# A change to a kernel

A Trainium2 kernel in raw Bass. Each change is traced through the code before it is run; then its result is given, and at the end why.

## The inputs

From the reference program:

~~~python
D_MODEL = 1024
BATCH = 1
SEQ = 256
DEPTH = 2
GRID_W = 64
CTX_LEN = 256
N_BRANCH = 4
WA = 256
CONF_K = 31
NA_HEADS = 4
NA_HEAD_DIM = 64
WB = NA_HEADS * NA_HEAD_DIM
NA_WIN_ROWS = 8
NA_WIN_COLS = 16
ATTN_SCALE = NA_HEAD_DIM ** -0.5
WC = 256
SC_K = 3
WD = 256
HY_ORDER = 2
HY_SHORT_K = 3
HY_PE_BANDS = 16
HY_PE_DIM = 1 + 2 * HY_PE_BANDS
HY_FILT_HID = 64
HY_FAST_DECAY = 0.3
HY_SLOW_DECAY = 1.5
HY_DECAY_TARGET = 1e-2
D_FF = 2816
N_MOD = 9
LN_EPS = 1e-5
ALPHA = (2 * DEPTH) ** 0.25
BETA = (8 * DEPTH) ** -0.25
OFF_A = 0
OFF_Q = OFF_A + 2 * WA
OFF_K = OFF_Q + WB
OFF_V = OFF_K + WB
OFF_SB = OFF_V + WB
OFF_SC = OFF_SB + WC
OFF_SX = OFF_SC + WC
OFF_HV = OFF_SX + WC
OFF_G = OFF_HV + (1 + HY_ORDER) * WD
P_IN = OFF_G + N_BRANCH * D_MODEL
kernel_name = 'hybrid_conv_na_hyena_diffusion_block'
~~~

The reference program's inputs, by name, type and shape:

~~~text
x: float32 [1, 256, 1024]
c: float32 [1, 1024]
ctx: float32 [1, 256, 1024]
c_ctx: float32 [1024]
w_mod: float32 [2, 1024, 9216]
b_mod: float32 [2, 9216]
post_ln_g: float32 [2, 3, 1024]
post_ln_b: float32 [2, 3, 1024]
ffn_w_in: float32 [2, 2, 1024, 5632]
ffn_w_out: float32 [2, 2, 2816, 1024]
w_in: float32 [2, 1024, 6912]
b_in: float32 [2, 6912]
conf_dw_w: float32 [2, 31, 256]
conf_dw_b: float32 [2, 256]
conf_ln_g: float32 [2, 256]
conf_ln_b: float32 [2, 256]
conf_w_proj: float32 [2, 256, 1024]
na_rpb: float32 [2, 4, 15, 31]
na_w_proj: float32 [2, 256, 1024]
sc_conv_w: float32 [2, 3, 256]
sc_w_proj: float32 [2, 256, 1024]
hy_sconv_w: float32 [2, 3, 768]
hy_sconv_b: float32 [2, 768]
hy_w1: float32 [2, 33, 64]
hy_b1: float32 [2, 64]
hy_w2: float32 [2, 64, 64]
hy_b2: float32 [2, 64]
hy_freq: float32 [2, 2, 64]
hy_w3: float32 [2, 64, 1024]
hy_bias: float32 [2, 2, 256]
hy_w_proj: float32 [2, 256, 1024]
w_out: float32 [2, 1024, 1024]
b_out: float32 [2, 1024]
~~~

## The kernel

This version passes the check below. Parts that the changes do not touch are left out, as marked.

~~~python
import math
from contextlib import ExitStack
import numpy as np
import concourse.bass as bass
from concourse import mybir
F32 = mybir.dt.float32
F32R = mybir.dt.float32r
ACT = mybir.ActivationFunctionType
ALU = mybir.AluOpType
AX = mybir.AxisListType
P = 128
D = 1024
KD = D // P
SEQ = 256
TOK = 2 * SEQ
DEPTH = 2
D_FF = 2816
JF = D_FF // P
CHUNKS = (8, 8, 6)
N_MOD = 9
MODT = N_MOD * KD
# ... lines 22 to 28 left out
GRID_W = 64
# ... lines 30 to 52 left out
N_SUB = 2 * DEPTH
MOD_IN = ((4, 4, 4), (4, 4, 4), (4, 0, 0), (0, 0, 0))
# ... lines 55 to 70 stand in the diff
        at["win", l] = u
        u += N_WIN
        at["gate", l] = u
# ... lines 74 to 79 left out
    assert q == DEPTH * MODT
    return at, modq, proj, u
AT, MODQ, PROJ, UNITS = plan()
# ... lines 83 to 92 stand in the diff
        for cc, j in enumerate(CHUNKS):
            if (ff, "in", cc) == (f, kind, c):
                return n
            n += (j // 2) if MOD_IN[ff][cc] else 0
            if (ff, "out", cc) == (f, kind, c):
                return n
            n += 2 if MOD_OUT[ff][cc] else 0
def win_tokens(l, m):
    return TOK if l < DEPTH - 1 or 6 <= m < 10 else SEQ
def build(nc, a, out):
    ctx = ExitStack()
    with ctx:
        def sb(name, shape, dt=F32):
            return ctx.enter_context(nc.sbuf_tensor(name, shape, dt))
        def sem(name):
            return ctx.enter_context(nc.semaphore(name))
        X = sb("X", [P, KD, TOK])
        Y = sb("Y", [P, KD, TOK])
        Hh = sb("Hh", [P, KD, TOK], F32R)
        Hl = sb("Hl", [P, KD, TOK], F32R)
        with nc.sbuf_tensor("UWORK", [P, 2 * KD * TOK], F32) as Wk:
# ... lines 114 to 121 stand in the diff
        spec = sb("spec", [P, DEPTH, 2, 2, ORDER, WB])
        dft = sb("dft", [P, 4, 2, SEQ])
# ... lines 124 to 128 left out
        S4 = sb("S4", [P, KD, 4], F32R)
# ... lines 130 to 132 left out
        small = sb("small", [P, 64])
        E = sb("E", [P, 5248])
# ... lines 135 to 138 left out
        tt = [E[:, 2048:2560], E[:, 2560:3072]]
        sq = [E[:, 3072:3584], E[:, 3584:4096]]
# ... lines 141 to 184 left out
        bank = [ctx.enter_context(nc.psum_tensor(f"bank{i}", [P, 512], F32)) for i in range(8)]
        def col(l, name, i=0, rows=slice(0, P)):
            g, r = VROW[name]
            return vec[rows, l, g, r + i:r + i + 1]
        s_c = sem("s_c")
        s_const = sem("s_const")
        s_xin = sem("s_xin")
# ... lines 192 to 197 stand in the diff
        cols_done = sem("cols_done")
        s4hi = sem("s4hi")
# ... lines 200 to 217 left out
        silu_done = sem("silu_done")
        prod_done = sem("prod_done")
        u_hi = sem("u_hi")
        u_lo = sem("u_lo")
        out_evac = sem("out_evac")
# ... lines 223 to 275 left out
        def ffn_tok(f):
            return TOK if f < 3 else SEQ
        NLN = 6 * DEPTH
# ... lines 279 to 284 left out
        NST = 2 + 6 + 2
        NCV = 8
# ... lines 287 to 303 stand in the diff
                l = q // MODT
                return rows(a["w_mod"][l], (q % MODT + i) * P + it * step * P)
            def xload():
# ... lines 307 to 343 stand in the diff
                rpb = a["na_rpb"]
                for r in range(ROWS):
                    for h in range(HEADS):
                        off = ((l * HEADS + h) * RPB_R + WIN_ROWS - 1 - r) * RPB_C + WIN_COLS - 1 - (GRID_W - 1)
                        src = bass.AP(tensor=rpb.tensor, offset=rpb.offset + off,
                                      ap=[[1, GRID_W], [RPB_C, ROWS], [1, GRID_W]])
                        sp.dma_start(rtab[GRID_W * (r % 2):GRID_W * (r % 2 + 1), r // 2, h, :, :],
                                     src).then_inc(s_rtab, 16)
# ... lines 352 to 377 left out
        def _(pool):
# ... lines 379 to 436 left out
            def masks(l):
# ... lines 438 to 440 left out
                for q in range(2):
                    for half in range(2):
                        rows = slice(GRID_W * half, GRID_W * half + GRID_W)
# ... lines 444 to 477 left out
        def _(act):
            def hi(u, it=0, per=0):
                step = landed(u + per) - landed(u) if per else 0
# ... lines 481 to 492 stand in the diff
                                     ACT.Copy).then_inc(mrow_done, 1)
            act.wait_ge(turned, 1)
            nc.scalar.activation(cs, bank[2][:, 0:16], ACT.Silu).then_inc(cols_done, 1)
# ... lines 496 to 510 stand in the diff
                act.wait_ge(x_turned, k + 1)
                nc.scalar.activation(X[:, k, :], bank[4 + k % 2][:], ACT.Copy, scale=ALPHA).then_inc(x_tile, 1)
                act.wait_ge(x_tile, k + 1)
                if k >= 2:
                    act.wait_ge(acc_step, k - 1)
# ... lines 516 to 524 stand in the diff
            def stats(n):
                T = lnt(n)
                act.wait_ge(stat_mm, 2 * n + 1)
                nc.scalar.activation(mean[:, 0:T], bank[0][:, 0:T], ACT.Copy).then_inc(stat_cp, 1)
# ... lines 529 to 531 left out
            def apply_post(n):
                nonlocal n_x, n_acc
                T, l, i = lnt(n), n // 6, (n % 6) // 2
                last = n == NLN - 1
# ... lines 536 to 549 left out
            def apply_mod(n):
                nonlocal n_h
                T, l, i = lnt(n), n // 6, (n % 6) // 2
                act.wait_ge(mod_done, modbase((0, 1, 1, 2, 3, 3)[n // 2], "in", 0))
                for k in range(KD):
# ... lines 555 to 557 left out
                    for s in range(T // SEQ):
                        t = slice(s * SEQ, (s + 1) * SEQ)
                        q = l * MODT + 24 * i + k
                        nc.scalar.activation(sq[k % 2][:, t], tt[k % 2][:, t], ACT.Identity,
                                             bias=modv[:, q, s:s + 1], scale=modv[:, q + 8, s:s + 1])\
                            .then_inc(h_full, 1)
# ... lines 564 to 580 stand in the diff
                if m >= 2:
                    act.wait_ge(acc_step, n_acc + 2 * (m - 1))
                nc.scalar.activation(sq[m % 2][:, 0:T], X[:, m, 0:T], ACT.Square).then_inc(sq_tile, 1)
            def ffn(f):
# ... lines 585 to 617 stand in the diff
                    for i in range(2):
# ... lines 619 to 627 left out
            def branch_hi(l, b, src, S):
                nc.scalar.activation(Bh[:, b, :, 0:S * SEQ], src[:, :, 0:S * SEQ], ACT.Copy).then_inc(b_hi, 1)
            def mixer(l):
                S = streams(l)
                T = S * SEQ
                u0 = AT["win", l]
                for i, m in enumerate(WIN_ORDER):
# ... lines 635 to 638 left out
                    src = bank[i % 4]
# ... lines 640 to 727 left out
                with act.Fori(0, KD // 2) as it:
                    for d in range(2):
# ... lines 730 to 741 left out
                        nc.scalar.activation(Uh[:, bass.ds(it * 2 + d, 1), 0:T].rearrange("p o t -> p (o t)"),
                                             acc1[:, 0:T], ACT.Copy).then_inc(m_hi, 1)
                u0 = AT["wout", l]
                for m in range(KD):
                    act.wait_ge(unit_done, u0 + m + 1)
# ... lines 747 to 751 left out
            for l in range(DEPTH):
                for sub in range(3):
                    n = 6 * l + 2 * sub + 1
                    if sub == 1:
# ... lines 756 to 761 stand in the diff
                        stats(n + 1)
                        apply_mod(n + 1)
            for i in range(4):
                act.wait_ge(o_turn, i + 1)
                nc.scalar.activation(xrow[:, i // 2, (i % 2) * 512:(i % 2 + 1) * 512], bank[4 + i][:],
                                     ACT.Copy).then_inc(o_copy, 1)
        @block.vector
# ... lines 769 to 777 stand in the diff
            def mod_cols(q0, it, step, nbody, nm):
                dve.wait_ge(mcol_mm, nbody + 1 + it)
                V.tensor_tensor(modv[:, bass.ds(it * step + q0, nm), :],
                                bank[7][:, 0:2 * nm].rearrange("p (i s) -> p i s", s=2),
                                bmod2[:, bass.ds(it * step + q0, nm), :], ALU.add).then_inc(mod_done, 1)
            V.memset(gate[:], 0.0).then_inc(gate_rdy, 1)
            V.memset(small[:, 32:33], 0.0).then_inc(prod_done, FREE)
# ... lines 785 to 796 stand in the diff
                for s in range(2):
                    V.tensor_copy(bmod2[:, l * MODT:(l + 1) * MODT, s], vec[:, l, 0, 0:MODT]).then_inc(cols_fix, 1)
                    nfix += 1
            dve.wait_ge(cols_fix, nfix)
            for l in range(DEPTH):
                v = bmod2[:, l * MODT:(l + 1) * MODT, :].rearrange("p (i k) s -> p i (k s)", i=3)
                V.tensor_scalar(v[:, :, 16:32], v[:, :, 16:32], 1.0, None, ALU.add).then_inc(cols_fix, 1)
                for r in (0, 24):
                    w = vec[:, l, 1, r:r + (24 if l < DEPTH - 1 else 16)]
# ... lines 806 to 818 stand in the diff
                    def sine_arg(i):
                        b = col(l, ("hy_b1", "hy_b2")[i], 0, slice(0, FH))
                        fr = col(l, "hy_f", i, slice(0, FH))
                        dve.wait_ge(f_mm, FM * l + i + 1)
                        c = B + FS * i
                        V.tensor_scalar(farg, bank[i][0:FH, 0:SEQ], b, fr, ALU.add, ALU.mult).then_inc(f_v, 1)
                        dve.wait_ge(f_v, c + 1)
                        V.tensor_scalar(fk, farg, 1.0 / TWO_PI, ROUND, ALU.mult, ALU.add).then_inc(f_v, 1)
                        dve.wait_ge(f_v, c + 2)
                        V.tensor_scalar(fk, fk, ROUND, -PI_HI, ALU.subtract, ALU.mult).then_inc(f_v, 1)
                        dve.wait_ge(f_v, c + 3)
                        V.tensor_tensor(farg, farg, fk, ALU.add).then_inc(f_v, 1)
# ... lines 831 to 873 left out
            def apply_post(n):
                T = lnt(n)
                dve.wait_ge(stat_v, 4 * n + 4)
                for k in range(KD):
# ... lines 878 to 881 left out
                    V.tensor_tensor(tt[k % 2][:, 0:T], tt[k % 2][:, 0:T], nmr[:, 0:T],
                                    ALU.subtract).then_inc(t_sub, 1)
            def apply_mod(n):
                T = lnt(n)
                def low(k):
                    dve.wait_ge(h_hi, 4 * n + k + 1)
                    V.tensor_tensor(Hl[:, k, 0:T], sq[k % 2][:, 0:T], Hh[:, k, 0:T].bitcast(F32),
                                    ALU.subtract).then_inc(h_lo, 1)
                for k in range(KD):
                    if k >= 2:
                        low(k - 2)
# ... lines 893 to 917 stand in the diff
            def tail(n, m, u, y):
                T = lnt(n)
                l = n // 6
                dve.wait_ge(unit_done, u + 1)
                if y is None:
                    V.tensor_scalar(tt[m % 2][:, 0:T], bank[4 + m % 2][:, 0:T], col(l, "b_out", m), None,
                                    ALU.add).then_inc(out_evac, 1)
                else:
                    V.tensor_tensor(tt[m % 2][:, 0:T], bank[4 + m % 2][:, 0:T], y, ALU.add).then_inc(out_evac, 1)
                dve.wait_ge(out_evac, FREE + n_evac(n) + m + 1)
                for s in range(T // SEQ):
                    t = slice(s * SEQ, (s + 1) * SEQ)
                    i = V.scalar_tensor_tensor(out=X[:, m, t], in0=tt[m % 2][:, t], scalar=gate[:, m, s:s + 1],
                                               in1=X[:, m, t], op0=ALU.mult, op1=ALU.add)
                i.then_inc(resid, 1)
            def set_gate(n, mod_bodies):
# ... lines 934 to 938 left out
                V.tensor_scalar(gate[:], modv[:, q:q + 8, :], 1.0 if sub == 1 else 0.5, None,
                                ALU.mult).then_inc(gate_rdy, 1)
                dve.wait_ge(gate_rdy, n // 2 + 2)
            def ffn(f):
# ... lines 943 to 980 stand in the diff
                n = 6 * l + 3
# ... lines 982 to 988 left out
                def conf_tap(j):
                    nonlocal ct
                    for i in range(BT):
                        src = cpad[:, i, 0:S, j:j + SEQ]
# ... lines 993 to 1002 left out
                def hy_short(i):
# ... lines 1004 to 1006 left out
                    for j in range(3):
                        src = hvpad[:, i, 0:S, j:j + SEQ]
# ... lines 1009 to 1044 left out
                for j in range(3):
                    for i in range(BT):
                        dst = tmpa[:, i, 0:T].rearrange("p (s t) -> p s t", s=S)
                        src = scpad[:, i, 0:S, j:j + SEQ]
# ... lines 1049 to 1183 left out
            for l in range(DEPTH):
                for sub in range(3):
                    n = 6 * l + 2 * sub + 1
                    if sub == 1:
# ... lines 1188 to 1193 stand in the diff
                        stats(n + 1)
                        apply_mod(n + 1)
        @block.tensor
        def _(pe):
            T_ = nc.tensor
            def split3(o, k, s, xh, xl, first, last):
# ... lines 1200 to 1215 stand in the diff
                    pe.wait_ge(mod_done, nbody + it)
                for x in range(nm):
                    i = T_.matmul(bank[7][:, 2 * x:2 * x + 2], modrow[:, x, :], sel[:], start=True, stop=True)
                i.then_inc(mcol_mm, 1)
            pe.wait_ge(s_c, 48)
            T_.transpose(bank[2][:, 0:16], crow, ident[0:16, 0:16]).then_inc(turned, 1)
            pe.wait_ge(s_const, 16 * (5 + DEPTH * 19))
# ... lines 1223 to 1268 left out
            def stats_direct(n):
# ... lines 1270 to 1277 left out
                T_.matmul(bank[1][:, 0:T], invD, acc2[:, 0:T], start=True, stop=True).then_inc(stat_mm, 1)
            def stats_sums(n):
                T = lnt(n)
                pe.wait_ge(acc_step, 24 * (n // 2) + 8 + 15)
                T_.matmul(bank[0][:, 0:T], invD, acc1[:, 0:T], start=True, stop=True).then_inc(stat_mm, 1)
                pe.wait_ge(acc_step, 24 * (n // 2) + 8 + 16)
                T_.matmul(bank[1][:, 0:T], invD, acc2[:, 0:T], start=True, stop=True).then_inc(stat_mm, 1)
            def ffn(f):
                T = ffn_tok(f)
                l, s = f // 2, f % 2
# ... lines 1288 to 1309 stand in the diff
                            first_main = False
# ... lines 1311 to 1331 stand in the diff
                        if nm:
                            mod_turn(nb_, nm, it)
            def n_evac_pe(f, c):
                return 56 * (f // 2) + (32 if f % 2 else 0) + 8 * c
            def mixer(l):
                S = streams(l)
                T = S * SEQ
                n = 6 * l + 2
                u0 = AT["win", l]
# ... lines 1341 to 1351 stand in the diff
                            for k in range(KD):
                                T_.matmul(o, Hh[:, k, tk], wh[u % 2][:, k, :], start=(k == 0), stop=False)
                                T_.matmul(o, Hh[:, k, tk], wl[u % 2][:, k, :], start=False, stop=False)
# ... lines 1355 to 1360 stand in the diff
                                        k == KD - 1)
                    mm.then_inc(unit_done, 1)
# ... lines 1363 to 1450 left out
                        mm.then_inc(hy_i, 1)
                pe.wait_ge(b_lo, 4 * (l + 1))
# ... lines 1453 to 1460 stand in the diff
                    for d in range(2):
                        for i, b in enumerate((0, 1, None, 2, 3)):
                            u = u0 + 5 * d + i
                            if b is not None:
# ... lines 1465 to 1471 stand in the diff
                                    mm = split3(bank[b4][:, 0:T], 2 * b4 + k, u % 2, Bh[:, b4, k, 0:T],
                                                Bl[:, b4, k, 0:T], k == 0, k == BT - 1)
                            mm.then_inc(unit_done, 1)
                u0 = AT["wout", l]
                pe.wait_ge(m_lo, 8 * (l + 1))
# ... lines 1477 to 1484 stand in the diff
            filters()
            stats_direct(0)
            for l in range(DEPTH):
# ... lines 1488 to 1541 left out
~~~

## The check

Each version is built for the chip and then run in the instruction-level simulator with its race detector on. The run must end, and the outputs must be finite and agree with the reference within bounds. A version can fail by a data race, a semaphore race, a deadlock, NaN or inf, wrong values, a read of memory that it has not written, or a refusal by the build. The simulator fills memory that was never written with NaN and refuses most reads of bytes that still belong to an earlier tile.

## Change 1, to the kernel above

~~~diff
--- before.py
+++ after.py
@@ -55,16 +55,16 @@
 MOD_OUT = ((2, 2, 2), (2, 2, 2), (0, 0, 0), (0, 0, 0))
 MOD_FIRST = 16
 def plan():
-    u, q = MOD_FIRST, MOD_FIRST
-    at, modq, proj = {("pre",): 0}, {("pre",): 0}, set()
+    u, q = 0, MOD_FIRST
+    at, modq, proj = {}, {}, set()
     def ffn(f):
         nonlocal u, q
         for c, n in enumerate(CHUNKS):
             at["in", f, c], modq["in", f, c] = u, q
-            u += (n // 2) * (4 + MOD_IN[f][c])
+            u += (n // 2) * 4
             q += (n // 2) * MOD_IN[f][c]
             at["out", f, c], modq["out", f, c] = u, q
-            u += 2 * (4 + MOD_OUT[f][c])
+            u += KD
             q += 2 * MOD_OUT[f][c]
     for l in range(DEPTH):
         ffn(2 * l)
@@ -83,10 +83,16 @@
 def landed(u):
     return 16 * (u // 2 + 1) + 48 * sum(1 for x in PROJ if x % 2 == u % 2 and x <= u)
 def body_in(nmod):
-    mains = [("a", 0), ("g", 0), ("a", 1), ("g", 1)]
-    return [x for i, w in enumerate(mains) for x in ([("m", i)] if nmod else []) + [w]]
+    mains = [("a", 0, 0), ("g", 0, 1), ("a", 1, 2), ("g", 1, 3)]
+    return [x for i, w in enumerate(mains) for x in ([("m", i, i)] if nmod else []) + [w]]
 def body_out(nmod):
-    return [("m", 0), ("o", 0), ("o", 1), ("m", 1), ("o", 2), ("o", 3)] if nmod else [("o", i) for i in range(4)]
+    mains = [("o", i, i) for i in range(4)]
+    return [("m", 0, 0)] + mains[:2] + [("m", 1, 1)] + mains[2:] if nmod else mains
+def mod_last(f, kind, c):
+    later = [(k, cc) for cc in range(len(CHUNKS)) for k in ("in", "out") if (MOD_IN if k == "in" else MOD_OUT)[f][cc]]
+    return bool(later) and later[-1] == (kind, c)
+def mod_end(f):
+    return MODQ["in", f + 1, 0] if f + 1 < N_SUB else DEPTH * MODT
 def modbase(f, kind, c):
     n = MOD_FIRST // 4
     for ff in range(N_SUB):
@@ -114,8 +120,12 @@
             pass
         Uh = sb("Uh", [P, KD, TOK], F32R)
         Ul = sb("Ul", [P, KD, TOK], F32R)
+        with nc.sbuf_tensor("MWORK", [P, 2, KD, P], F32) as mraw:
+            pass
         Bh = sb("Bh", [P, 4, BT, TOK], F32R)
         Bl = sb("Bl", [P, 4, BT, TOK], F32R)
+        mwh = [Bh[:, 2 + s, :, :].rearrange("p i (k c) -> p (i k) c", c=P) for s in range(2)]
+        mwl = [Bl[:, s, :, :].rearrange("p i (k c) -> p (i k) c", c=P) for s in range(2)]
         raw = [sb(f"raw{s}", [P, KD, P]) for s in range(2)]
         wh = [sb(f"wh{s}", [P, KD, P], F32R) for s in range(2)]
         wl = [sb(f"wl{s}", [P, KD, P], F32R) for s in range(2)]
@@ -192,6 +202,10 @@
         w_landed = [sem(f"w_landed{s}") for s in range(2)]
         hi_done = sem("hi_done")
         lo_done = sem("lo_done")
+        m_landed = [sem(f"m_landed{s}") for s in range(2)]
+        mhi_done = sem("mhi_done")
+        mlo_done = sem("mlo_done")
+        munit_done = sem("munit_done")
         unit_done = sem("unit_done")
         zero_done = sem("zero_done")
         turned = sem("turned")
@@ -287,17 +301,23 @@
         AV0 = 24
         FREE = 2
         FREE_MIX = 4
+        FREE_LO = 4
         def mix_at(l, d):
             return FREE_MIX + 56 * l + 7 * d
         block = ctx.enter_context(nc.Block())
         @block.sync
         def _(sp):
             def unit(u, k, it, per, srcs):
-                if u >= 2:
-                    sp.wait_ge(lo_done, u - 1 + it * per)
-                    sp.nop(nofuse=True)
+                sp.wait_ge(lo_done, FREE_LO + 2 * (u - 1) + it * (2 * per))
+                sp.nop(nofuse=True)
                 for lo, n, src in srcs:
                     sp.dma_start(raw[u % 2][:, lo:lo + n, :], src).then_inc(w_landed[u % 2], 16)
+            def mod_unit(q, it, step, i):
+                n = q + i
+                if n >= 2:
+                    sp.wait_ge(mlo_done, n - 1 + it * step)
+                    sp.nop(nofuse=True)
+                sp.dma_start(mraw[:, n % 2, :, :], mod_src(q, it, step, i)).then_inc(m_landed[n % 2], 16)
             def rows(w, c0):
                 return w.rearrange("(k p) n -> p k n", p=P)[:, :, bass.ds(c0, P)]
             def mod_src(q, it, step, i):
@@ -307,37 +327,38 @@
                 for t in range(2):
                     sp.dma_start(xrow[:, t, :], a["x"][0, t * P:(t + 1) * P, :]).then_inc(s_xin, 16)
                     sp.dma_start(xrow[:, 2 + t, :], a["ctx"][0, t * P:(t + 1) * P, :]).then_inc(s_xin, 16)
-            for i in range(2):
-                unit(i, KD, 0, 0, [(0, KD, mod_src(0, 0, 0, i))])
-            xload()
-            unit(2, KD, 0, 0, [(0, KD, mod_src(0, 0, 0, 2))])
-            unit(3, KD, 0, 0, [(0, KD, mod_src(0, 0, 0, 3))])
+            for i in range(4):
+                mod_unit(0, 0, 0, i)
+                if i == 1:
+                    xload()
             with sp.Fori(0, MOD_FIRST // 4 - 1) as it:
                 for i in range(4):
-                    unit(4 + i, KD, it, 4, [(0, KD, mod_src(4, it, 4, i))])
+                    mod_unit(4, it, 4, i)
             def ffn(f):
                 l, s = f // 2, f % 2
+                if f in (1, 2):
+                    sp.wait_ge(unit_done, AT["wout", 0])
                 j0 = 0
                 for c, n in enumerate(CHUNKS):
                     u0, q0 = AT["in", f, c], MODQ["in", f, c]
                     body = body_in(MOD_IN[f][c])
                     with sp.Fori(0, n // 2) as it:
-                        for i, (kind, x) in enumerate(body):
+                        for kind, x, i in body:
                             if kind == "m":
-                                src = mod_src(q0, it, 4, x)
+                                mod_unit(q0, it, 4, x)
                             else:
                                 src = rows(a["ffn_w_in"][l, s],
                                            (D_FF if kind == "g" else 0) + (j0 + x) * P + it * 2 * P)
-                            unit(u0 + i, KD, it, len(body), [(0, KD, src)])
+                                unit(u0 + i, KD, it, 4, [(0, KD, src)])
                     u0, q0 = AT["out", f, c], MODQ["out", f, c]
                     body = body_out(MOD_OUT[f][c])
                     with sp.Fori(0, 2) as it:
-                        for i, (kind, x) in enumerate(body):
+                        for kind, x, i in body:
                             if kind == "m":
-                                unit(u0 + i, KD, it, len(body), [(0, KD, mod_src(q0, it, 2, x))])
+                                mod_unit(q0, it, 2, x)
                             else:
                                 w = a["ffn_w_out"][l, s, j0 * P:(j0 + n) * P, :]
-                                unit(u0 + i, n, it, len(body), [(0, n, rows(w, x * P + it * 4 * P))])
+                                unit(u0 + i, n, it, 4, [(0, n, rows(w, x * P + it * 4 * P))])
                     j0 += n
             def mixer(l):
                 sp.wait_ge(unit_done, AT["win", l])
@@ -481,12 +502,19 @@
                 act.wait_ge(w_landed[u % 2], landed(u) + it * step)
                 if u >= 2:
                     act.wait_ge(unit_done, u - 1 + it * per)
-                nc.scalar.activation(wh[u % 2][:], raw[u % 2][:], ACT.Copy).then_inc(hi_done, 1)
+                for h in range(2):
+                    k = slice(h * KD // 2, (h + 1) * KD // 2)
+                    nc.scalar.activation(wh[u % 2][:, k, :], raw[u % 2][:, k, :], ACT.Copy).then_inc(hi_done, 1)
             def nxt(u, it=0, per=0):
                 if per or u + 2 < UNITS:
                     hi(u + 2, it, per)
-            def rows_out(u, n_prev, it, per, nm):
-                act.wait_ge(unit_done, u + 1 + it * per)
+            def mhi(q, it=0, step=0):
+                act.wait_ge(m_landed[q % 2], 16 * (q // 2 + 1) + it * (8 * step))
+                if q >= 2:
+                    act.wait_ge(munit_done, q - 1 + it * step)
+                nc.scalar.activation(mwh[q % 2], mraw[:, q % 2, :, :], ACT.Copy).then_inc(mhi_done, 1)
+            def rows_out(q, n_prev, it, step, nm):
+                act.wait_ge(munit_done, q + 1 + it * step)
                 act.wait_ge(mcol_mm, n_prev + it)
                 nc.scalar.activation(modrow[:, 0:nm, :],
                                      bank[6][0:4, 0:nm * P].rearrange("p (i c) -> p i c", i=nm),
@@ -496,15 +524,15 @@
             act.wait_ge(cols_done, 1)
             for s in range(2):
                 nc.scalar.activation(S4[:, :, 2 * s], cs[:, 8 * s:8 * s + 8], ACT.Copy).then_inc(s4hi, 1)
-            hi(0)
-            hi(1)
+            mhi(0)
+            mhi(1)
             act.wait_ge(turned, 3)
             for l in range(DEPTH):
                 nc.scalar.activation(vec[:, l, :, :], bank[l][:, 0:NG * P].rearrange("p (g c) -> p g c", g=NG),
                                      ACT.Copy).then_inc(cols_done, 1)
             for i in range(4):
-                nxt(i)
-            act.wait_ge(unit_done, 4)
+                mhi(i + 2)
+            act.wait_ge(munit_done, 4)
             nc.scalar.activation(modrow[:, 0:4, :], bank[6][0:4, :].rearrange("p (i c) -> p i c", i=4),
                                  ACT.Copy).then_inc(mrow_done, 1)
             for k in range(KD):
@@ -516,9 +544,10 @@
                 nc.scalar.activation(sq[k % 2][:], X[:, k, :], ACT.Square).then_inc(sq_tile, 1)
             with act.Fori(0, MOD_FIRST // 4 - 1) as it:
                 for i in range(4):
-                    act.wait_ge(unit_done, 5 + i + it * 4)
-                    nxt(4 + i, it, 4)
+                    mhi(6 + i, it, 4)
                 rows_out(7, 1, it, 4, 4)
+            hi(0)
+            hi(1)
             n_x = KD
             n_h = 0
             n_acc = KD
@@ -564,17 +593,18 @@
                     n_h += 1
                     act.wait_ge(h_full, hfull_at(n, k))
                     nc.scalar.activation(Hh[:, k, 0:T], sq[k % 2][:, 0:T], ACT.Copy).then_inc(h_hi, 1)
-            def post(kind, x, u, it, per, f, c, nbody, nm):
-                if kind == "m" and x == nm - 1:
-                    rows_out(u, nbody, it, per, nm)
-                if kind == "g":
-                    T = ffn_tok(f)
-                    J = f * JF + sum(CHUNKS[:c]) + x
-                    act.wait_ge(unit_done, u + 1 + it * per)
-                    nc.scalar.activation(tt[x][:, 0:T], bank[2 * x + 1][:, 0:T], ACT.Silu).then_inc(silu_done, 1)
-                    act.wait_ge(prod_done, FREE + J + 1 + it * 2)
-                    nc.scalar.activation(Uh[:, bass.ds(it * 2 + x, 1), 0:T].rearrange("p o t -> p (o t)"),
-                                         sq[x][:, 0:T], ACT.Copy).then_inc(u_hi, 1)
+            def mod_step(q, it, step, x, nbody, nm, ahead):
+                if ahead:
+                    mhi(q + x + 2, it, step)
+                if x == nm - 1:
+                    rows_out(q + x, nbody, it, step, nm)
+            def hidden(f, c, x, u, it):
+                T = ffn_tok(f)
+                J = f * JF + sum(CHUNKS[:c]) + x
+                nc.scalar.activation(tt[x][:, 0:T], bank[2 * x + 1][:, 0:T], ACT.Silu).then_inc(silu_done, 1)
+                act.wait_ge(prod_done, FREE + J + 1 + it * 2)
+                nc.scalar.activation(Uh[:, bass.ds(it * 2 + x, 1), 0:T].rearrange("p o t -> p (o t)"),
+                                     sq[x][:, 0:T], ACT.Copy).then_inc(u_hi, 1)
             def tail(n, m):
                 T = lnt(n)
                 act.wait_ge(resid, 8 * (n // 2) + m + 1)
@@ -585,33 +615,43 @@
                 l, s = f // 2, f % 2
                 n = 6 * l + (1 if s == 0 else 5)
                 for c, nj in enumerate(CHUNKS):
-                    u0 = AT["in", f, c]
-                    nm = MOD_IN[f][c]
-                    body = body_in(nm)
-                    with act.Fori(0, nj // 2) as it:
-                        for i, (kind, x) in enumerate(body):
-                            act.wait_ge(unit_done, u0 + i + 1 + it * len(body))
-                            nxt(u0 + i, it, len(body))
-                            post(kind, x, u0 + i, it, len(body), f, c, modbase(f, "in", c), nm)
-                    u0 = AT["out", f, c]
-                    nm = MOD_OUT[f][c]
-                    body = body_out(nm)
+                    u0, q0, nm = AT["in", f, c], MODQ["in", f, c], MOD_IN[f][c]
+                    nb_ = modbase(f, "in", c)
+                    def in_body(it, ahead):
+                        for kind, x, i in body_in(nm):
+                            if kind == "m":
+                                act.wait_ge(munit_done, q0 + x + 1 + it * 4)
+                                mod_step(q0, it, 4, x, nb_, nm, ahead or x < 2)
+                                continue
+                            act.wait_ge(unit_done, u0 + i + 1 + it * 4)
+                            nxt(u0 + i, it, 4)
+                            if kind == "g":
+                                hidden(f, c, x, u0 + i, it)
+                    peel = mod_last(f, "in", c)
+                    with act.Fori(0, nj // 2 - peel) as it:
+                        in_body(it, True)
+                    if peel:
+                        in_body(nj // 2 - 1, False)
+                    u0, q0, nm = AT["out", f, c], MODQ["out", f, c], MOD_OUT[f][c]
+                    nb_ = modbase(f, "out", c)
+                    def out_body(it, last):
+                        for kind, x, i in body_out(nm):
+                            if kind == "m":
+                                act.wait_ge(munit_done, q0 + x + 1 + it * 2)
+                                mod_step(q0, it, 2, x, nb_, nm, not (last and it == 1))
+                                continue
+                            act.wait_ge(unit_done, u0 + i + 1 + it * 4)
+                            if last:
+                                nxt(u0 + 4 * it + i)
+                                tail(n, 4 * it + x)
+                            else:
+                                nxt(u0 + i, it, 4)
                     if c < len(CHUNKS) - 1:
                         with act.Fori(0, 2) as it:
-                            for i, (kind, x) in enumerate(body):
-                                act.wait_ge(unit_done, u0 + i + 1 + it * len(body))
-                                nxt(u0 + i, it, len(body))
-                                post(kind, x, u0 + i, it, len(body), f, c, modbase(f, "out", c), nm)
+                            out_body(it, False)
                     else:
                         for it in range(2):
-                            for i, (kind, x) in enumerate(body):
-                                u = u0 + it * len(body) + i
-                                act.wait_ge(unit_done, u + 1)
-                                nxt(u)
-                                if kind == "m":
-                                    post(kind, x, u, 0, 0, f, c, modbase(f, "out", c) + it, nm)
-                                else:
-                                    tail(n, 4 * it + x)
+                            out_body(it, True)
             def filters():
                 act.wait_ge(acc_step, KD)
                 for l in range(DEPTH):
@@ -756,6 +796,9 @@
                         mixer(l)
                     else:
                         ffn(2 * l + sub // 2)
+                    if n in (3, 5):
+                        for i in range(2):
+                            mhi(MODQ["in", n // 2, 0] + i)
                     stats(n)
                     apply_post(n)
                     if n < NLN - 1:
@@ -769,9 +812,15 @@
         def _(dve):
             V = nc.vector
             def lo(u, it=0, per=0):
-                dve.wait_ge(hi_done, u + 1 + it * per)
-                V.tensor_tensor(wl[u % 2][:], raw[u % 2][:], wh[u % 2][:].bitcast(F32),
-                                ALU.subtract).then_inc(lo_done, 1)
+                for h in range(2):
+                    k = slice(h * KD // 2, (h + 1) * KD // 2)
+                    dve.wait_ge(hi_done, 2 * u + 1 + h + it * (2 * per))
+                    V.tensor_tensor(wl[u % 2][:, k, :], raw[u % 2][:, k, :], wh[u % 2][:, k, :].bitcast(F32),
+                                    ALU.subtract).then_inc(lo_done, 1)
+            def mlo(q, it=0, step=0):
+                dve.wait_ge(mhi_done, q + 1 + it * step)
+                V.tensor_tensor(mwl[q % 2], mraw[:, q % 2, :, :], mwh[q % 2].bitcast(F32),
+                                ALU.subtract).then_inc(mlo_done, 1)
             def nxt(u, it=0, per=0):
                 if per or u + 2 < UNITS:
                     lo(u + 2, it, per)
@@ -785,12 +834,13 @@
             V.memset(small[:, 33:34], 0.0).then_inc(out_evac, FREE)
             V.memset(small[:, 34:35], 0.0).then_inc(mix_step, FREE_MIX)
             V.memset(small[:, 35:36], 0.0).then_inc(sig_done, FREE_MIX)
+            V.memset(small[:, 36:37], 0.0).then_inc(lo_done, FREE_LO)
             dve.wait_ge(s4hi, 2)
             for s in range(2):
                 V.tensor_tensor(S4[:, :, 2 * s + 1], cs[:, 8 * s:8 * s + 8], S4[:, :, 2 * s].bitcast(F32),
                                 ALU.subtract).then_inc(s4lo, 1)
-            lo(0)
-            lo(1)
+            mlo(0)
+            mlo(1)
             dve.wait_ge(cols_done, 3)
             nfix = 0
             for l in range(DEPTH):
@@ -806,13 +856,15 @@
                     V.tensor_scalar(w, w, ALPHA, None, ALU.mult).then_inc(cols_fix, 1)
                 nfix += 3
             for i in range(4):
-                nxt(i)
+                mlo(i + 2)
             dve.wait_ge(cols_fix, nfix)
             mod_cols(0, 0, 0, 0, 4)
             with dve.Fori(0, MOD_FIRST // 4 - 1) as it:
                 for i in range(4):
-                    nxt(4 + i, it, 4)
+                    mlo(6 + i, it, 4)
                 mod_cols(4, it, 4, 1, 4)
+            lo(0)
+            lo(1)
             def filters():
                 for l in range(DEPTH):
                     B = FV * l
@@ -893,25 +945,25 @@
                     V.tensor_tensor(tt[k % 2][:, 0:T], X[:, k, 0:T], rstd[:, 0:T], ALU.mult).then_inc(t_mul, 1)
                 low(KD - 2)
                 low(KD - 1)
-            def post(kind, x, u, it, per, f, c, nbody, nm, q0, last):
+            def hidden(f, c, x, it):
                 T = ffn_tok(f)
-                if kind == "g":
-                    J = f * JF + sum(CHUNKS[:c]) + x
-                    dve.wait_ge(silu_done, J + 1 + it * 2)
-                    V.tensor_tensor(sq[x][:, 0:T], tt[x][:, 0:T], bank[2 * x][:, 0:T],
-                                    ALU.mult).then_inc(prod_done, 1)
-                    dve.wait_ge(u_hi, J + 1 + it * 2)
-                    V.tensor_tensor(Ul[:, bass.ds(it * 2 + x, 1), 0:T].rearrange("p o t -> p (o t)"),
-                                    sq[x][:, 0:T],
-                                    Uh[:, bass.ds(it * 2 + x, 1), 0:T].rearrange("p o t -> p (o t)").bitcast(F32),
-                                    ALU.subtract).then_inc(u_lo, 1)
-                if kind == "o":
-                    dve.wait_ge(unit_done, u + 1 + it * per)
-                    y = Y[:, bass.ds(it * 4 + x, 1), 0:T].rearrange("p o t -> p (o t)")
-                    if c == 0:
-                        V.tensor_copy(y, bank[4 + x % 2][:, 0:T]).then_inc(out_evac, 1)
-                    else:
-                        V.tensor_tensor(y, bank[4 + x % 2][:, 0:T], y, ALU.add).then_inc(out_evac, 1)
+                J = f * JF + sum(CHUNKS[:c]) + x
+                dve.wait_ge(silu_done, J + 1 + it * 2)
+                V.tensor_tensor(sq[x][:, 0:T], tt[x][:, 0:T], bank[2 * x][:, 0:T],
+                                ALU.mult).then_inc(prod_done, 1)
+                dve.wait_ge(u_hi, J + 1 + it * 2)
+                V.tensor_tensor(Ul[:, bass.ds(it * 2 + x, 1), 0:T].rearrange("p o t -> p (o t)"),
+                                sq[x][:, 0:T],
+                                Uh[:, bass.ds(it * 2 + x, 1), 0:T].rearrange("p o t -> p (o t)").bitcast(F32),
+                                ALU.subtract).then_inc(u_lo, 1)
+            def partial(f, c, x, u, it):
+                T = ffn_tok(f)
+                dve.wait_ge(unit_done, u + 1 + it * 4)
+                y = Y[:, bass.ds(it * 4 + x, 1), 0:T].rearrange("p o t -> p (o t)")
+                if c == 0:
+                    V.tensor_copy(y, bank[4 + x % 2][:, 0:T]).then_inc(out_evac, 1)
+                else:
+                    V.tensor_tensor(y, bank[4 + x % 2][:, 0:T], y, ALU.add).then_inc(out_evac, 1)
             def n_evac(n):
                 l, sub = n // 6, (n % 6) // 2
                 return 56 * l + (16, 24, 48)[sub]
@@ -943,38 +995,48 @@
                 l, s = f // 2, f % 2
                 n = 6 * l + (1 if s == 0 else 5)
                 for c, nj in enumerate(CHUNKS):
-                    u0, q0 = AT["in", f, c], MODQ["in", f, c]
-                    nm = MOD_IN[f][c]
-                    body = body_in(nm)
+                    u0, q0, nm = AT["in", f, c], MODQ["in", f, c], MOD_IN[f][c]
                     nb_ = modbase(f, "in", c)
-                    with dve.Fori(0, nj // 2) as it:
-                        for i, (kind, x) in enumerate(body):
-                            nxt(u0 + i, it, len(body))
-                            post(kind, x, u0 + i, it, len(body), f, c, 0, 0, 0, False)
+                    def in_body(it, ahead):
+                        for kind, x, i in body_in(nm):
+                            if kind == "m":
+                                if ahead or x < 2:
+                                    mlo(q0 + x + 2, it, 4)
+                                continue
+                            nxt(u0 + i, it, 4)
+                            if kind == "g":
+                                hidden(f, c, x, it)
                         if nm:
                             mod_cols(q0, it, 4, nb_, nm)
-                    u0, q0 = AT["out", f, c], MODQ["out", f, c]
-                    nm = MOD_OUT[f][c]
-                    body = body_out(nm)
+                    peel = mod_last(f, "in", c)
+                    with dve.Fori(0, nj // 2 - peel) as it:
+                        in_body(it, True)
+                    if peel:
+                        in_body(nj // 2 - 1, False)
+                    u0, q0, nm = AT["out", f, c], MODQ["out", f, c], MOD_OUT[f][c]
                     nb_ = modbase(f, "out", c)
+                    def out_body(it, last):
+                        for kind, x, i in body_out(nm):
+                            if kind == "m":
+                                if not (last and it == 1):
+                                    mlo(q0 + x + 2, it, 2)
+                                continue
+                            if last:
+                                m = 4 * it + x
+                                nxt(u0 + m)
+                                tail(n, m, u0 + m, Y[:, m, 0:ffn_tok(f)])
+                            else:
+                                nxt(u0 + i, it, 4)
+                                partial(f, c, x, u0 + i, it)
+                        if nm:
+                            mod_cols(q0, it, 2, nb_, nm)
                     if c < len(CHUNKS) - 1:
                         with dve.Fori(0, 2) as it:
-                            for i, (kind, x) in enumerate(body):
-                                nxt(u0 + i, it, len(body))
-                                post(kind, x, u0 + i, it, len(body), f, c, 0, 0, 0, False)
-                            if nm:
-                                mod_cols(q0, it, 2, nb_, nm)
+                            out_body(it, False)
                     else:
                         set_gate(n, nb_)
                         for it in range(2):
-                            for i, (kind, x) in enumerate(body):
-                                u = u0 + it * len(body) + i
-                                nxt(u)
-                                if kind == "o":
-                                    m = 4 * it + x
-                                    tail(n, m, u, Y[:, m, 0:ffn_tok(f)])
-                            if nm:
-                                mod_cols(q0 + 2 * it, 0, 0, nb_ + it, nm)
+                            out_body(it, True)
             def mixer(l):
                 S = streams(l)
                 T = S * SEQ
@@ -1188,6 +1250,9 @@
                         mixer(l)
                     else:
                         ffn(2 * l + sub // 2)
+                    if n in (3, 5):
+                        for i in range(2):
+                            mlo(MODQ["in", n // 2, 0] + i)
                     stats(n)
                     apply_post(n)
                     if n < NLN - 1:
@@ -1200,16 +1265,16 @@
                 T_.matmul(o, wh[s][:, k, :], xh, start=first, stop=False)
                 T_.matmul(o, wh[s][:, k, :], xl, start=False, stop=False)
                 return T_.matmul(o, wl[s][:, k, :], xh, start=False, stop=last)
-            def split_in(u, it=0, per=0):
-                pe.wait_ge(lo_done, u + 1 + it * per)
-            def mod_unit(u, x, it=0, per=0):
-                split_in(u, it, per)
-                s = u % 2
+            def split_in(u, k, it=0, per=0):
+                if k in (0, KD // 2):
+                    pe.wait_ge(lo_done, FREE_LO + 2 * u + 1 + k // (KD // 2) + it * (2 * per))
+            def mod_unit(q, x, it=0, step=0):
+                pe.wait_ge(mlo_done, q + 1 + it * step)
+                o = bank[6][0:4, x * P:(x + 1) * P]
                 for k in range(KD):
-                    T_.matmul(bank[6][0:4, x * P:(x + 1) * P], S4[:, k, :], wh[s][:, k, :], start=(k == 0), stop=False)
-                    i = T_.matmul(bank[6][0:4, x * P:(x + 1) * P], S4[:, k, :], wl[s][:, k, :], start=False,
-                                  stop=(k == KD - 1))
-                i.then_inc(unit_done, 1)
+                    T_.matmul(o, S4[:, k, :], mwh[q % 2][:, k, :], start=(k == 0), stop=False)
+                    i = T_.matmul(o, S4[:, k, :], mwl[q % 2][:, k, :], start=False, stop=(k == KD - 1))
+                i.then_inc(munit_done, 1)
             def mod_turn(nbody, nm, it=0):
                 pe.wait_ge(mrow_done, nbody + 1 + it)
                 if nbody:
@@ -1288,22 +1353,21 @@
                 n = 6 * l + (0 if s == 0 else 4)
                 for c, nj in enumerate(CHUNKS):
                     J0 = f * JF + sum(CHUNKS[:c])
-                    u0 = AT["in", f, c]
-                    nm = MOD_IN[f][c]
+                    u0, q0, nm = AT["in", f, c], MODQ["in", f, c], MOD_IN[f][c]
                     body = body_in(nm)
                     nb_ = modbase(f, "in", c)
                     with pe.Fori(0, nj // 2) as it:
                         first_main = True
-                        for i, (kind, x) in enumerate(body):
+                        for kind, x, i in body:
                             u = u0 + i
                             if kind == "m":
-                                mod_unit(u, x, it, len(body))
+                                mod_unit(q0 + x, x, it, 4)
                                 continue
                             if kind == "a":
                                 pe.wait_ge(prod_done, FREE + J0 + x - 1 + it * 2)
-                            split_in(u, it, len(body))
                             o = bank[2 * x + (kind == "g")][:, 0:T]
                             for k in range(KD):
+                                split_in(u, k, it, 4)
                                 if c == 0 and first_main:
                                     pe.wait_ge(h_lo, 4 * n + k + 1)
                                 m = split3(o, k, u % 2, Hh[:, k, 0:T], Hl[:, k, 0:T], k == 0, k == KD - 1)
@@ -1311,21 +1375,20 @@
                             m.then_inc(unit_done, 1)
                         if nm:
                             mod_turn(nb_, nm, it)
-                    u0 = AT["out", f, c]
-                    nm = MOD_OUT[f][c]
+                    u0, q0, nm = AT["out", f, c], MODQ["out", f, c], MOD_OUT[f][c]
                     body = body_out(nm)
                     nb_ = modbase(f, "out", c)
                     pe.wait_ge(u_lo, J0 + nj)
                     ev = n_evac_pe(f, c)
                     with pe.Fori(0, 2) as it:
-                        for i, (kind, x) in enumerate(body):
+                        for kind, x, i in body:
                             u = u0 + i
                             if kind == "m":
-                                mod_unit(u, x, it, len(body))
+                                mod_unit(q0 + x, x, it, 2)
                                 continue
                             pe.wait_ge(out_evac, FREE + ev + x - 1 + it * 4)
-                            split_in(u, it, len(body))
                             for k in range(nj):
+                                split_in(u, k, it, 4)
                                 m = split3(bank[4 + x % 2][:, 0:T], k, u % 2, Uh[:, k, 0:T], Ul[:, k, 0:T],
                                            k == 0, k == nj - 1)
                             m.then_inc(unit_done, 1)
@@ -1341,11 +1404,11 @@
                 nw = N_WIN * l
                 for i, m in enumerate(WIN_ORDER):
                     u = u0 + i
-                    split_in(u)
                     if i >= 4:
                         pe.wait_ge(win_evac, nw + i - 3)
                     TT = win_tokens(l, m)
                     if 8 <= m < 10:
+                        split_in(u, KD // 2)
                         for t in range(4):
                             o = bank[i % 4][:, t * P:(t + 1) * P]
                             tk = slice(t * P, (t + 1) * P)
@@ -1355,6 +1418,7 @@
                                 mm = T_.matmul(o, Hl[:, k, tk], wh[u % 2][:, k, :], start=False, stop=(k == KD - 1))
                     else:
                         for k in range(KD):
+                            split_in(u, k)
                             if i == 0:
                                 pe.wait_ge(h_lo, 4 * n + k + 1)
                             mm = split3(bank[i % 4][:, 0:TT], k, u % 2, Hh[:, k, 0:TT], Hl[:, k, 0:TT], k == 0,
@@ -1453,8 +1517,8 @@
                 u0 = AT["gate", l]
                 pe.wait_ge(at_oc, g0 + nb)
                 def gate_unit(u, b, it, per):
-                    split_in(u, it, per)
                     for k in range(KD):
+                        split_in(u, k, it, per)
                         mm = split3(bank[4 + b][:, 0:T], k, u % 2, Hh[:, k, 0:T], Hl[:, k, 0:T], k == 0, k == KD - 1)
                     mm.then_inc(unit_done, 1)
                 with pe.Fori(0, KD // 2) as it:
@@ -1465,7 +1529,7 @@
                                 pe.wait_ge(sig_done, FREE_MIX + 32 * l + 4 * d + b - 3 + it * 8)
                                 gate_unit(u, b, it, 10)
                                 continue
-                            split_in(u, it, 10)
+                            split_in(u, KD // 2, it, 10)
                             pe.wait_ge(mix_step, mix_at(l, d) + it * 14)
                             for b4 in range(4):
                                 for k in range(BT):
@@ -1477,8 +1541,8 @@
                 ev = 56 * l + 24
                 for m in range(KD):
                     pe.wait_ge(out_evac, FREE + ev + m - 1)
-                    split_in(u0 + m)
                     for k in range(KD):
+                        split_in(u0 + m, k)
                         mm = split3(bank[4 + m % 2][:, 0:T], k, (u0 + m) % 2, Uh[:, k, 0:T], Ul[:, k, 0:T],
                                     k == 0, k == KD - 1)
                     mm.then_inc(unit_done, 1)
~~~

### Trace

1. Hunks in order.
- `plan()`: unit numbers now cover only main weights from 0. Modulation units use `q` numbers.
- `landed`, `body_in` and `body_out` give each entry its own index `i`. `mod_last` and `mod_end` are new.
- Allocation: `mraw` is a freed tensor before `Bh`; `mwh` lies in `Bh[:, 2:4]`, `mwl` in `Bl[:, 0:2]`.
- New semaphores: `m_landed[2]`, `mhi_done`, `mlo_done`, `munit_done`. `FREE_LO = 4` is added.
- Sync: `mod_unit`, a wait at `f in (1, 2)`, `per` becomes 4.
- ScalarE: `hi` in two halves, `mhi`, peeled last body, `mhi` at `n in (3, 5)`.
- VectorE: the mirror of that, plus a memset on `small[:, 36:37]`.
- TensorE: `split_in` per half, and `mod_unit` on `mwh`/`mwl`.

2. Counts. `q` starts at 16. In f=0 the in bodies give 4·4+4·4+3·4 = 44 and the out bodies 3·4 = 12, so q ends at 72. In f=1 it ends at 128. In f=2, c=0 adds 16, giving 144 = DEPTH·MODT, so the hidden assertion on q holds. No loop crosses 72, so `l = q // MODT` in `mod_src` is right. Every unit start stays even in the ffn chunks (16, 8, 16, 8, 12, 8), and removed units were even too, so slot parity matches the unrolled and looped forms.

3. Space and shape. `mraw` takes 2·8·128·4 = 8192 bytes. `Bh` takes 4·2·512·4 = 16384 with BT=2. If the freed bytes are reused as for UWORK, `mraw` covers `Bh[:, 0:2]`, and `mwh` starts at byte 8192. `Bh[:, 2 + s]` is [P, 2, 512]; the rearrange gives [P, 8, 128] with unit gaps merged (step 128 through both i and k). The three do not overlap. ScalarE and VectorE reach SBUF legally and the matmuls read F32R written by those engines.

4. Halves of a unit. `hi` increments `hi_done` twice, `lo` waits `2 * u + 1 + h + it * (2 * per)`. For u=0: 1, 2; for u=1: 3, 4. `lo_done` begins at 4 by the memset. Sync u=0 waits 2, u=1 waits 4, u=2 waits 6, which needs both halves of `lo(0)`. TensorE u=0 waits 5 at k=0 and 6 at k=4. The six-row chunk still reaches k=4, so both halves are awaited before `unit_done`; thus `hi`'s wait on `unit_done >= u - 1` also covers VectorE's reading of `wh`. Projection and 8<=m<10 units call `split_in(u, KD // 2)`, which waits for both. In the six-row chunk rows 6 and 7 of `raw` hold older full loads, since units 0 and 1 wrote all eight.

5. Modulation slots. `mhi(q)` waits `m_landed[q % 2] >= 16 * (q // 2 + 1)`. With step 4, each slot receives two loads a trip, 32 = 8·4; with step 2, 16 = 8·2. Load n waits `mlo_done >= n - 1`, so unit n−2 is consumed and each slot has one load in flight. The DMA page of the Trainium skill warns of two loads sharing one semaphore; this wait excludes that. `mhi(q)` waits `munit_done >= q - 1`, so TensorE has finished the old `mwh` and `mwl`.

6. Preamble. ScalarE makes 0, 1, then 2..5, then over three trips 6..9, 10..13, 14..17. VectorE does the same. The last `mhi(16)` and `mhi(17)` need loads from sync's `ffn(0)`: M16 (mlo 15), A0 (`lo_done` 2, the memset), M17 (mlo 16). All of these can be met before `rows_out`, which waits `munit_done` 16. `hi(0)` and `hi(1)` follow; A1 waits 4. No circle.

7. Do the interleaved streams block one another? Sync in trip: M0 A0 M1 A1 M2 A2 M3 A3. ScalarE: `mhi(M2)`, `hi(A2)`, `mhi(M3)`, `hi(A3)`, then M4, A4, M5, A5. M2 stands behind A1, which needs `lo` two units back, already made. In an out trip sync has M0 A0 A1 M1 A2 A3. `mhi(M2)` at m0 needs A2 and A3 issued, needing `lo(A0)` and `lo(A1)`, both ahead. `mhi(M3)` at m1 needs A4 and A5, hence `lo(A2)` and `lo(A3)`; ScalarE ran `hi` for both at o0 and o1, and VectorE ran `lo`. In trip 1, the next chunk's M'0 stands behind A6 and A7, needing `lo(A4)` and `lo(A5)`, made at o2 and o3 of trip 0. M'1 stands behind A8, needing `lo(A6)`, made at o0. The chain advances.

8. Ends of the stream. For f=0 and f=1, `later[-1]` is ("out", 2), so no peel; trip 0 fetches `q0+2`, `q0+3`, and trip 1 fetches none. For f=2, `mod_last` is true at ("in", 0): `Fori(0, 3)`, then `in_body(3, False)`, where x=0, 1 give 142 and 143 and x=2, 3 give none. `bool(later)` is False for f=3, so nothing is peeled. TensorE and sync run four trips, matching 3+1. Units 72, 73 are made at n=3 and 128, 129 at n=5, with M129 waiting `mlo_done` 128, reached in trip 0 of f=1's last out chunk. `mod_cols(q0, it, 2, nb_, nm)` equals the old `q0 + 2 * it`.

9. Does borrowed memory collide with mixer 0? Going in, ScalarE's last `rows_out` waits `munit_done >= 72`; TensorE had waited for every `mlo`, so `branch_hi` cannot overtake readers of `mraw` or `mwh`. `Bl` is written by VectorE; the visible `b_hi`/`b_lo` pairing suggests it waits for ScalarE, but those lines are left out. Coming out, M72 waits `unit_done >= AT["wout", 0]`, after all projection matmuls, which had waited `b_lo` 4. `mhi(72)` waits for that load and `mlo(72)` for `mhi_done`. With the wait, M72's order is closed.

10. That same wait might stall sync: it asks only for units before `wout`, while the wout loads are issued earlier. `hi` of the two first f=1 units is asked at the last wout units, later than the wait. M72 and M73 need `mlo_done` 71 and 72, already reached. Before mixer 1, `munit_done` 144 is awaited by `rows_out` in the peeled trip.

11. PSUM banks 6 and 7. `mod_turn` waits `mrow_done` before the next body writes bank 6, and `mod_cols` order is as before. `hidden` keeps the `prod_done` and `u_hi` waits, with `unit_done` awaited just above it. VectorE's `tail` receives `u0 + m`, and i equals x in out bodies, so bank and unit agree.

12. Left-out lines may hold other users of `Bh`, `Bl`, `small[:, 36:37]`, or `hi_done`/`lo_done` counts; the printed lines show none.

13. Nothing found fails. The riskiest new access is the load of q=72 into `mraw` over `Bh[:, 0:2]`, closed by `sp.wait_ge(unit_done, AT["wout", 0])`; next is the peeled body, which ends exactly at 143. The forecast is a pass, with the remaining doubt on unseen users of the borrowed buffers.

Verdict before the run: it passes the check (chance of passing: 83 in 100).

### Result

The version passed the check.

## Why change 1 passed

A near version failed with a data race:

~~~text
RaceCondition: Single-core race (core 0)
WRITE(raw0) without proper synchronization with prior op READ(raw0) which is DVE instruction #125, but this WRITE is only synchronized with DVE instructions through #124. The current op is SDMA packets on HWDGE queue of SP (qSPDynamicHW) engines 0,1,2,3,4,5,6,7,8,9,10,11,12,13,14,15 (#29 on engine 0).
Prior Instruction I-6628 : DVE TensorTensor wait:S[hi_done]>=R[DVE_tmp_6625] out=[dt.float32r@wl0_set:[[1024, 128], [1, 512]]] in=[dt.float32@raw0_set:[[1024, 128], [1, 512]], dt.float32@wh0_set:[[1024, 128], [1, 512]]] op=AluOpType.subtract  update:S[lo_done]++1
[cut]
~~~

From that version to this one (the hunks that bear on the fault; 2 others are left out):

~~~diff
--- before.py
+++ after.py
@@ -302,4 +302,5 @@
         FREE = 2
         FREE_MIX = 4
+        FREE_LO = 4
         def mix_at(l, d):
             return FREE_MIX + 56 * l + 7 * d
@@ -308,7 +309,6 @@
         def _(sp):
             def unit(u, k, it, per, srcs):
-                if u >= 2:
-                    sp.wait_ge(lo_done, 2 * (u - 1) + it * (2 * per))
-                    sp.nop(nofuse=True)
+                sp.wait_ge(lo_done, FREE_LO + 2 * (u - 1) + it * (2 * per))
+                sp.nop(nofuse=True)
                 for lo, n, src in srcs:
                     sp.dma_start(raw[u % 2][:, lo:lo + n, :], src).then_inc(w_landed[u % 2], 16)
@@ -833,4 +835,5 @@
             V.memset(small[:, 34:35], 0.0).then_inc(mix_step, FREE_MIX)
             V.memset(small[:, 35:36], 0.0).then_inc(sig_done, FREE_MIX)
+            V.memset(small[:, 36:37], 0.0).then_inc(lo_done, FREE_LO)
             dve.wait_ge(s4hi, 2)
             for s in range(2):
@@ -1264,5 +1268,5 @@
             def split_in(u, k, it=0, per=0):
                 if k in (0, KD // 2):
-                    pe.wait_ge(lo_done, 2 * u + 1 + k // (KD // 2) + it * (2 * per))
+                    pe.wait_ge(lo_done, FREE_LO + 2 * u + 1 + k // (KD // 2) + it * (2 * per))
             def mod_unit(q, x, it=0, step=0):
                 pe.wait_ge(mlo_done, q + 1 + it * step)
~~~

The riskiest place is the renumbering. `u, q = 0, MOD_FIRST` puts main units 0 and 1 inside the first `sp.Fori` body of `ffn(0)`, so one traced instruction also loads units 4, 8 and 12 into `raw0`.

The near version guarded the load with `if u >= 2:`. That test sees the constant `u`, 0 or 1, and drops the wait from every trip. Its message shows the result: a queue write to `raw0` ordered through DVE #124, while #125, a `lo` half reading `raw0`, is not covered. The likely load is unit 4, the first later trip; the message does not name the trip.

The passing version always waits: `sp.wait_ge(lo_done, FREE_LO + 2 * (u - 1) + it * (2 * per))`. For u=0 that is 2 in trip 0, met by the memset that adds 4. In trip 1 it is 10, the memset's 4 plus six halves of units 0 to 2, so unit 2 has left `raw0`. `split_in` carries the same offset, 5 and 6 for unit 0.

The rule comes from the code and the message: a wait that a Python test on the base index drops is absent in all trips. The borrowed `mraw` memory is guarded separately by `sp.wait_ge(unit_done, AT["wout", 0])`. The run shows only the simulator's view; a chip run is not run.

The trace in hindsight. No step that bears on the verdict is false. Two slips do no harm: step 1 lists `landed` among the changed functions, though the diff shows it only as unchanged context, and step 2 calls the assertion on q hidden, though `assert q == DEPTH * MODT` is printed. Step 4 decided it: waits of 2, 4 and 6 at sync, 5 and 6 at TensorE, recounted and right. It evaluated the sync wait only for trip 0; trip 1 of u=0, value 10, is where the near version broke, and step 7 covers the later trips only by saying which `lo` each load needs. Steps 9 and 12 rested on left-out lines about `branch_hi`, the `Bl` writer and other users of the counts; the pass settles these for the simulator.

To carry over. When renumbering moves the first units of a double-buffered stream into a hardware loop, check that a Python guard such as `if u >= 2:` does not drop the buffer-free wait from later trips, and that every wait carries any starting credit.
